# A change to a kernel

A Trainium2 kernel in raw Bass. Each change is traced through the code before it is run; then its result is given, and at the end why.

## The inputs

From the reference program:

~~~python
D_MODEL = 1024
BATCH = 1
SEQ = 1024
DEPTH = 1
CHUNK = 64
CONV_WIDTH = D_MODEL
CONV_GROUPS = 16
CONV_K = 3
LRU_WIDTH = D_MODEL
LRU_HEADS = 16
LRU_HEAD_DIM = LRU_WIDTH // LRU_HEADS
LRU_CONV_K = 4
LRU_C = 8.0
D_FF = ((-(-8 * D_MODEL // 3)) + 255) // 256 * 256
RMS_EPS = 1e-6
IN_WIDTHS = (CONV_WIDTH, CONV_WIDTH, CONV_WIDTH, LRU_WIDTH, LRU_WIDTH, D_MODEL, D_MODEL)
IN_TOTAL = sum(IN_WIDTHS)
SPLIT_POINTS = tuple(int(v) for v in np.cumsum(IN_WIDTHS)[:-1])
D_MIX = 2 * D_MODEL
SSD_WIDTH = D_MIX // 2
SSD_HEAD_DIM = 64
SSD_HEADS = SSD_WIDTH // SSD_HEAD_DIM
SSD_GROUPS = 2
SSD_STATE = 128
SSD_CONV = 4
SSD_XBC = SSD_WIDTH + 2 * SSD_GROUPS * SSD_STATE
ML_WIDTH = D_MIX - SSD_WIDTH
ML_HEADS = 8
ML_HEAD_DIM = ML_WIDTH // ML_HEADS
ML_CONV = 4
IN_COLS = (SSD_WIDTH + SSD_XBC + SSD_HEADS) + (4 * ML_WIDTH + 2 * ML_HEADS)
MOE_GROUPS = 4
EXPERTS_PER_GROUP = 8
N_EXPERTS = MOE_GROUPS * EXPERTS_PER_GROUP
TOP_K = 2
D_EXPERT = D_MODEL // 2
EPS = 1e-6
def setup_inputs(seed=0):
    out = dict(first_inputs(seed))
    for name, value in second_inputs(seed + 1).items():
        if name != "x":
            out[name + "_2"] = value
    return out
def setup_inputs(seed=0):
    import zlib
    import numpy as np
    out = dict(_drawn_inputs(seed))
    spreads = {}
    factors = {'lru_ba': 8.0,
     'lru_bx': 6.587,
     'gate_bias': 4.955,
     'ml_conv_b_2': 4.792,
     'ml_i_bias_2': 64.0,
     'ml_norm_w_2': 3.8,
     'router_g_b_2': 11.458,
     'router_e_b_2': 12.808,
     'norm_f_w_2': 8.193,
     'ssd_conv_b_2': 3.663,
     'ssd_norm_w_2': 4.361,
     'norm2_w_2': 3.383}
    for name, (base, spread) in spreads.items():
        noise = np.random.default_rng([zlib.crc32(name.encode()), seed]).standard_normal(out[name].shape)
        drawn = base * np.exp(spread * noise) if base else spread * noise
        out[name] = __import__('jax').numpy.asarray(drawn.astype(out[name].dtype))
    for name, factor in factors.items():
        out[name] = (out[name] * factor).astype(out[name].dtype)
    return out
~~~

## The kernel

This version passes the check below. Parts that the changes do not touch are left out, as marked.

~~~python
from contextlib import ExitStack
import concourse.bass as bass
from concourse import mybir
F32 = mybir.dt.float32
F32R = mybir.dt.float32r
I32 = mybir.dt.int32
U32 = mybir.dt.uint32
ACT = mybir.ActivationFunctionType
ALU = mybir.AluOpType
AX = mybir.AxisListType.X
P = 128
EPS = 1e-6
USED = []
def wait(eng, sem, value):
    if isinstance(value, int) and value <= 0:
        return
    eng.wait_ge(sem, value)
def steps(eng, n, body, end=None):
# ... lines 19 to 23 left out
    def __init__(self, eng, sem, per=0):
        self.eng, self.sem, self.per, self.base, self.n = eng, sem, per, 0, 0
# ... lines 26 to 30 left out
    def wait(self):
        self.eng.wait_ge(self.sem, self.base + self.n)
# ... lines 33 to 42 left out
    def sb(self, name, shape, dt=F32):
        return self.ctx.enter_context(self.nc.sbuf_tensor(name, shape, dt))
    def ps(self, name, shape, dt=F32):
        return self.ctx.enter_context(self.nc.psum_tensor(name, shape, dt))
    def sem(self, name):
        s = self.nc.alloc_semaphore(name)
        USED.append(s)
        return s
    def sems(self, name, n):
        return [self.sem(f"{name}{i}") for i in range(n)]
def recycle_semaphores(nc):
    nc.clear_and_free_semaphores(list(USED))
    nc.all_engine_barrier()
    USED.clear()
def f32(ap):
    return ap.bitcast(F32)
# ... lines 59 to 69 left out
def norm_parts(nc, c, tag, x_tm, gain_row, out_hl, x_dram=None, x_out=None, row_gain=None, rows_out=None, x_ready=None,
               turned=None):
# ... lines 72 to 89 left out
    s_x = c.sems(f"{tag}_x_loaded", tiles if x_dram is not None else 0)
# ... lines 91 to 99 left out
    s_hi = c.sem(f"{tag}_high")
    s_lo = c.sem(f"{tag}_low")
# ... lines 102 to 209 left out
def norm_transpose(nc, tag, x_tm, gain_row, out_hl, x_dram=None, x_out=None, row_gain=None):
# ... lines 211 to 256 left out
def mm3(nc, out, w_hl, x_hl, first, last):
    nc.tensor.matmul(out, w_hl[0], x_hl[0], start=first, stop=False)
    nc.tensor.matmul(out, w_hl[0], x_hl[1], start=False, stop=False)
    return nc.tensor.matmul(out, w_hl[1], x_hl[0], start=False, stop=last)
def first_mixers(nc, A, h_hl, scr):
    S, D = A.x.shape[1], A.x.shape[2]
    KT, FT, HALF = D // P, D // P, S // 2
# ... lines 264 to 270 left out
    with ExitStack() as ctx:
        c = Core(nc, ctx)
        stage = c.sb("m1_stage", [P, 3, KT, P])
        w_hl = [c.sb(f"m1_w_hl{s}", [P, 2, KT, P], F32R) for s in range(3)]
# ... lines 275 to 296 left out
        loaded = c.sems("m1_w_loaded", 3)
        s_hi, s_lo, s_mm = c.sem("m1_w_high"), c.sem("m1_w_low"), c.sem("m1_products")
# ... lines 299 to 309 left out
        w_v = A.w_in[0].rearrange("(k p) (j f m) -> p k j f m", p=P, m=P, f=FT)
# ... lines 311 to 517 left out
def merge_mixers(nc, A, scr, hl):
    S, D = A.x.shape[1], A.x.shape[2]
    KT, HALF = D // P, S // 2
    with ExitStack() as ctx:
# ... lines 522 to 527 left out
        stage = c.sb("mg_stage", [P, 2, KT, P])
        w_hl = [c.sb(f"mg_w_hl{s}", [P, 2, KT, P], F32R) for s in range(2)]
# ... lines 530 to 532 left out
        s_mm, s_read, s_sum, s_mh, s_ml = (c.sem("mg_products"), c.sem("mg_gated"), c.sem("mg_summed"),
                                                  c.sem("mg_high"), c.sem("mg_low"))
        block = ctx.enter_context(nc.Block(no_gpsimd_drain=True))
        w_v = [w[0].rearrange("(k p) (m n) -> p k m n", p=P, n=P) for w in (A.w_out_a, A.w_out_b)]
# ... lines 537 to 627 left out
def add_product(nc, tag, x_tm, hl, w_v, x_dram=None, norm=None):
    tiles, D = x_tm.shape[1], x_tm.shape[2]
    HALF, K = D // 2, hl.shape[2]
    NB, NS = 4, 4
    with ExitStack() as ctx:
        c = Core(nc, ctx)
        stage = c.sb(f"{tag}_stage", [P, NS, HALF])
        w_hl = [c.sb(f"{tag}_w_hl{h}", [P, 2, K, HALF], F32R) for h in range(2)]
        ps = [c.ps(f"{tag}_ps{b}", [P, HALF]) for b in range(NB)]
        s_w, s_x = c.sems(f"{tag}_w_loaded", NS), c.sem(f"{tag}_x_loaded")
        s_hi, s_lo, s_mm, s_add = c.sem(f"{tag}_w_high"), c.sem(f"{tag}_w_low"), c.sem(f"{tag}_products"), c.sem(f"{tag}_added")
# ... lines 639 to 711 left out
def feed_forward(nc, A, x_tm, hl):
    tiles, D = x_tm.shape[1], x_tm.shape[2]
    S = tiles * P
    KT, HALF = D // P, 512
# ... lines 716 to 718 left out
    NB = 4
    with ExitStack() as ctx:
# ... lines 721 to 730 left out
        s_hi, s_lo = c.sems("ff_w_high", 3), c.sems("ff_w_low", 3)
# ... lines 732 to 735 left out
        w_v = [w[0].rearrange("(k p) (f m) -> p k f m", p=P, m=P) for w in (A.w_ffn_gate, A.w_ffn_up)]
# ... lines 737 to 845 left out
def narrow_rows(nc, ps, w_hl, hl):
    KT, HALF = hl.shape[2], ps.shape[2]
# ... lines 848 to 855 left out
        last = nc.tensor.transpose(ps[:, t], rows[:, t * P:(t + 1) * P], ident[0:n, 0:n])
    return last
SSD_HEADS, SSD_GROUPS, ML_HEADS = 16, 2, 8
class Over:
    def __init__(self, nc, at, end):
        self.nc, self.at, self.end = nc, at, end
    def take(self, name, shape, dt=F32):
        n = 4
        for s in shape[1:]:
            n *= s
        t = self.nc.alloc_sbuf_tensor_at(name, shape, dt, offset=self.at)
        self.at += -(-n // 32) * 32
        assert self.at <= self.end, name
        return t
def projections(nc, A, x_tm, at, hl, scr):
    KT, S = hl.shape[2], hl.shape[3]
    T, D, HALF = S // P, KT * P, 512
    NB, NS, NH = 4, 4, 4
# ... lines 874 to 883 left out
    K = 4
# ... lines 885 to 890 left out
    with ExitStack() as ctx:
# ... lines 892 to 898 left out
        stage = c.sb("pj_stage", [P, NS, HALF])
        out = c.sb("pj_out", [P, NB, HALF])
        at_w = nc.sbuf_base
        w_hl = [c.sb(f"pj_w_hl{h}", [P, 2, KT, HALF], F32R) for h in range(2)]
        gone = Over(nc, at_w, nc.sbuf_base)
        s_w, s_ost = c.sems("pj_w_loaded", NS), c.sems("pj_out_stored", NB)
        s_hi, s_lo, s_mm, s_out = c.sem("pj_w_high"), c.sem("pj_w_low"), c.sem("pj_products"), c.sem("pj_out_ready")
# ... lines 906 to 914 left out
        c_w, c_st = c.sems("pc_w_loaded", 2), c.sems("pc_stored", 2)
# ... lines 916 to 918 left out
        upper, cum_rows = gone.take("gv_upper", [P, P]), gone.take("gv_cum_rows", [HS, S])
        neg_g, g_r = gone.take("gv_neg_g", [HM, S]), gone.take("gv_g", [HM, S])
        ps_cum = ps[0:HS, 1:3].rearrange("p a n -> p (a n)")
        s_up, s_pcum, s_cum, s_cumst = (c.sem(f"gv_{n}") for n in ("ones_set", "cum_summed", "cum_ready", "cum_stored"))
        gates = gone.take("gv_gates", [P, T, NG])
        bias, alog = gone.take("gv_bias", [P, NG]), gone.take("gv_alog", [P, HS])
        sgn = gone.take("gv_x", [P, T, HS + HM])
        t1, t2, t3, t4 = (gone.take(f"gv_t{n}", [P, T, HS + HM]) for n in range(4))
        ident = gone.take("gv_ident", [P, P])
        rows, ones = gone.take("gv_rows", [HM, 2, S]), gone.take("gv_ones", [HM, P])
        b_r, u_r = gone.take("gv_b", [HM, S]), gone.take("gv_u", [HM, S])
        m0 = gone.take("gv_m0", [HM, T + 1])
        e_in, e_out = gone.take("gv_e_in", [HM, 3, S]), gone.take("gv_e_out", [HM, 3, S])
# ... lines 932 to 935 left out
        s_gm, s_gr, s_gt = c.sem("pg_products"), c.sem("pg_rows_copied"), c.sem("pg_turned")
        s_in, s_id, s_ch, s_abs, s_e = (c.sem(f"gv_{n}") for n in ("loaded", "consts", "dve_chain", "abs_ready", "exp"))
# ... lines 938 to 943 stand in the diff
            for n in range(NH * KT):
                h, k = divmod(n, KT)
                wait(sp, s_lo, n - NS + 1)
                sp.dma_start(stage[:, n % NS], row_w[h][:, k]).then_inc(s_w[n % NS], 16)
# ... lines 948 to 960 left out
            sp.wait_ge(s_mm, NH * T)
            for row, off in ((A.ssd_dt_bias_2[0], 0), (A.ml_i_bias_2[0], HS), (A.ml_f_bias_2[0], HS + HM)):
                n = row.shape[0]
                sp.dma_start(bias[:, off:off + n], row.rearrange("(a n) -> a n", a=1).broadcast_to([P, n])).then_inc(s_in, 16)
            sp.dma_start(alog[:], A.ssd_a_log_2[0].rearrange("(a n) -> a n", a=1).broadcast_to([P, HS])).then_inc(s_in, 16)
# ... lines 966 to 971 stand in the diff
            on_pool(pool)
            stores(pool)
            for g in range(NH * T):
                h, t = divmod(g, T)
# ... lines 976 to 982 left out
            pool.wait_ge(s_mm, NH * T)
# ... lines 984 to 993 left out
            for f in range(NCOL):
                if f == 12:
                    pool.wait_ge(s_cum, 2)
                    pool.wait_ge(s_er, 1)
                    for n, src in ((0, neg_g[:]), (1, e_out[:, 0])):
                        pool.dma_start(scr.rows[:, n].rearrange("t h n -> h t n"),
                                       src.rearrange("h (t n) -> h t n", n=P)).then_inc(s_cumst, 16)
                    pool.dma_start(scr.cum.rearrange("t h n -> h t n"),
                                   cum_rows[:].rearrange("h (t n) -> h t n", n=P)).then_inc(s_cumst, 16)
# ... lines 1003 to 1007 left out
            for b in range(NB):
                pool.wait_ge(s_ost[b], 16 * (NH * T // NB))
            for b in range(2):
                pool.wait_ge(c_st[b], 16 * (NCOL // 2))
            pool.wait_ge(s_cumst, 48)
        @block.scalar
        def _(act):
            def w_high(n):
# ... lines 1016 to 1022 stand in the diff
                if g >= NB:
                    act.wait_ge(s_ost[g % NB], 16 * (g // NB))
                nc.scalar.activation(out[:, g % NB], ps[:, g % NB], ACT.Copy if g < 2 * T else ACT.Silu).then_inc(s_out, 1)
            def c_high(f):
# ... lines 1027 to 1029 left out
                nc.scalar.activation(cw_hl[b][:, 0], cstage[:, b], ACT.Copy).then_inc(c_hi, 1)
            def free_result(f):
                b = f % 2
                if f < 2:
                    act.wait_ge(s_ost[2 * b], 16 * (NH * T // NB))
                    act.wait_ge(s_ost[2 * b + 1], 16 * (NH * T // NB))
                else:
                    act.wait_ge(c_st[b], 16 * (f // 2))
            def read(f):
# ... lines 1039 to 1041 left out
                if f < NCV:
                    wait(act, c_conv, f - 1)
                    nc.scalar.activation(xb[b][:, K - 1:], pair, ACT.Copy).then_inc(c_read, 1)
# ... lines 1045 to 1070 left out
            for n in range(3):
                w_high(KT + n)
            for g in range(2, NH * T):
                h, t = divmod(g, T)
                if h + 1 < NH and not (h == 0 and t < 3):
                    w_high(KT * (h + 1) + t)
                row_out(g)
                if g == 3 * T:
                    act.wait_ge(s_gin, 32)
                    nc.scalar.activation(g_hl[:, 0], gstage[:], ACT.Copy).then_inc(s_gh, 1)
# ... lines 1081 to 1083 left out
            for f in range(1, NCOL):
# ... lines 1085 to 1088 left out
                    silu(f - 2)
                if f == 2:
                    act.wait_ge(s_abs, 1)
# ... lines 1092 to 1097 stand in the diff
            read(NCOL - 1)
        @block.vector
        def _(dve):
            v, ch = nc.vector, Chain(dve, s_ch)
            conv = Chain(dve, c_dv, K - 1)
            def w_low(n):
                h, k = divmod(n, KT)
                dve.wait_ge(s_hi, n + 1)
                v.tensor_tensor(w_hl[h % 2][:, 1, k], stage[:, n % NS], f32(w_hl[h % 2][:, 0, k]), ALU.subtract).then_inc(s_lo, 1)
            def c_low(f):
                b = f % 2
                dve.wait_ge(c_hi, f + 1)
                v.tensor_tensor(cw_hl[b][:, 1], cstage[:, b], f32(cw_hl[b][:, 0]), ALU.subtract).then_inc(c_lo, 1)
            def work(f):
                b = f % 2
# ... lines 1113 to 1122 left out
            wide = lambda ap: ap.unsqueeze(1).to_broadcast([P, T, ap.shape[1]])
# ... lines 1124 to 1126 left out
            def gate_sizes():
                dve.wait_ge(s_in, 64)
# ... lines 1129 to 1142 left out
            def gate_maxima(tiles):
                for k in tiles:
                    cut = slice(k * P, (k + 1) * P)
# ... lines 1146 to 1151 left out
                    ch.inc(v.scalar_tensor_tensor(e_in[:, 1, cut], b_r[:, cut], -1.0, g_r[:, cut], ALU.mult, ALU.subtract))
                    ch.link(v.tensor_scalar(e_in[:, 2, cut], u_r[:, cut], g_r[:, last], None, ALU.subtract))
            norm_x(dve, 0)
            for t in range(T):
# ... lines 1156 to 1161 left out
                if t < KT // 2:
                    w_low(2 * t)
                    w_low(2 * t + 1)
# ... lines 1165 to 1167 left out
            for n in range(KT, NH * KT):
                w_low(n)
            dve.wait_ge(s_gh, 1)
            v.tensor_tensor(g_hl[:, 1], gstage[:], f32(g_hl[:, 0]), ALU.subtract).then_inc(s_gl, 1)
# ... lines 1172 to 1174 left out
            dve.wait_ge(c_zero, 2)
            for f in range(1, NCOL):
# ... lines 1177 to 1182 stand in the diff
                    dve.wait_ge(s_id, 4)
                    gate_sizes()
# ... lines 1185 to 1205 left out
        def _(pe):
            def product(g):
# ... lines 1208 to 1212 left out
                for k in range(KT):
                    if t == 0:
                        pe.wait_ge(s_lo, h * KT + k + 1)
                    last = mm3(nc, ps[:, g % NB], (hl[:, 0, k, tok], hl[:, 1, k, tok]),
                               (w_hl[h % 2][:, 0, k], w_hl[h % 2][:, 1, k]), k == 0, k == KT - 1)
                last.then_inc(s_mm, 1)
# ... lines 1219 to 1236 left out
            for f in range(NCOL):
                column(f)
                if f == 0:
                    pe.wait_ge(s_gl, 1)
                    pe.wait_ge(s_out, NH * T)
# ... lines 1242 to 1246 left out
                elif f == 5:
                    pe.wait_ge(s_gate, 1)
                    for k in range(T):
                        cut = slice(k * P, (k + 1) * P)
                        nc.tensor.transpose(ps_r[:, 0, cut], gates[:, k, HS:HS + HM], ident[:])
                        last = nc.tensor.transpose(ps_r[:, 1, cut], t4[:, k, HS:], ident[:])
# ... lines 1253 to 1259 left out
                elif f == 10:
                    pe.wait_ge(s_er, 1)
                    for k in range(T):
                        cut = slice(k * P, (k + 1) * P)
                        for n in range(4):
# ... lines 1265 to 1303 stand in the diff
        (d_xdt, d_xdec, d_cb, d_m, d_y1, d_yb, d_y, d_st, d_ch, d_rs, d_n, d_yt, d_yl, d_add) = (
            c.sem(f"sd_dve_{n}") for n in ("xdt", "xdec", "cb", "m", "y1", "psB_read", "y", "state", "chain", "rstd", "normed",
                                           "yt", "low", "added"))
        (g_x, g_l, g_st) = (c.sem(f"sd_pool_{n}") for n in ("x", "causal", "state"))
# ... lines 1308 to 1315 stand in the diff
            return 5 * k + (6 if k + 1 < NC else 3) + j
        @block.sync
        def _(sp):
            def chunk_loads(k):
                if k >= 2:
# ... lines 1321 to 1327 stand in the diff
                    sp.wait_ge(d_y, k - 1)
                sp.dma_start(z[:, k % 2], scr.z[k]).then_inc(s_z[k % 2], 16)
# ... lines 1330 to 1341 stand in the diff
        def _(pool):
            nc.gpsimd.memset(upper[:], 1.0).then_inc(s_c0, 1)
            nc.gpsimd.memset(ident[:], 0.0).then_inc(s_c0, 1)
            nc.gpsimd.memset(after[:], 1.0).then_inc(s_c0, 1)
            nc.gpsimd.memset(neg[:], 0.0).then_inc(s_c0, 1)
            nc.gpsimd.memset(ones[:], 1.0).then_inc(s_c1, 1)
            nc.gpsimd.memset(eps[:], EPS).then_inc(s_c1, 1)
            pool.wait_ge(s_c0, 4)
            nc.gpsimd.affine_select(out=upper[:], in_=upper[:], compare_op=ALU.is_ge, fill=0.0, base=0, pattern=[[1, P]],
                                    channel_multiplier=-1).then_inc(s_c1, 1)
            nc.gpsimd.affine_select(out=neg[:], in_=neg[:], compare_op=ALU.is_ge, fill=-1e30, base=0, pattern=[[1, P]],
                                    channel_multiplier=-1).then_inc(s_c1, 1)
            nc.gpsimd.affine_select(out=after[:], in_=after[:], compare_op=ALU.is_gt, fill=0.0, base=0, pattern=[[-1, P]],
# ... lines 1355 to 1374 stand in the diff
                    pool.wait_ge(p_inter, k)
                    pool.wait_ge(d_st, k)
# ... lines 1377 to 1382 left out
        def _(act):
            def front(k):
# ... lines 1385 to 1387 left out
                for j in range(2):
                    n = front_use(k, j)
                    act.wait_ge(p_A, n + 1)
                    nc.scalar.activation(x_r[:, j * 512:(j + 1) * 512], psA[:, n % 2], ACT.Copy).then_inc(a_A, 1)
                n = front_use(k, 2)
                act.wait_ge(p_A, n + 1)
# ... lines 1394 to 1407 stand in the diff
            nc.scalar.activation(e3[:], sums, ACT.Exp).then_inc(a_e, 1)
            front(0)
# ... lines 1410 to 1417 stand in the diff
                    decay(k + 1, 0)
                act.wait_ge(d_y, k + 1)
                for g in range(G):
                    cut = slice(g * GW, (g + 1) * GW)
                    nc.scalar.activation(sq[:, cut], y[:, cut], ACT.Square, accum_out=ssq[:, g:g + 1]).then_inc(a_sq, 1)
                act.wait_ge(a_sq, G * (k + 1))
                wait(act, d_rs, k)
# ... lines 1425 to 1433 stand in the diff
        @block.vector
        def _(dve):
            v, ch = nc.vector, Chain(dve, d_ch)
            both = lambda ps: ps[:].rearrange("p a (h d) -> p (a h) d", d=HD)
            def inputs(k):
                dve.wait_ge(a_A, 3 * k + 2)
                wait(dve, p_in, k)
                v.tensor_tensor(heads(xdt[:]), heads(x_r[:]), per_head(scr.dt[:, k]), ALU.mult).then_inc(d_xdt, 1)
                dve.wait_ge(d_xdt, k + 1)
                wait(dve, p_state, k)
                v.tensor_tensor(heads(xdec[:]), heads(xdt[:]), per_head(e3[:, 1, k]), ALU.mult).then_inc(d_xdec, 1)
# ... lines 1445 to 1447 left out
                dve.wait_ge(d_cb, k + 1)
            def matrices(k, g):
# ... lines 1450 to 1460 stand in the diff
                for h in range(2):
# ... lines 1462 to 1476 stand in the diff
                    dve.wait_ge(p_A, result_use(k - 1, 1) + 1)
                    v.tensor_tensor(heads(y[:]), both(psC), per_head(e3[:, 0, k]), ALU.mult).then_inc(d_y1, 1)
# ... lines 1479 to 1486 left out
                ch.link(v.tensor_tensor(y[:], y[:], xd[:], ALU.add))
# ... lines 1488 to 1502 left out
                for g in range(G):
                    cut = slice(g * GW, (g + 1) * GW)
# ... lines 1505 to 1515 stand in the diff
                    dve.wait_ge(p_A, n + 1)
                    v.tensor_tensor(yt[:, 4 * j:4 * j + 4], quad(n), norm[:, 4 * j:4 * j + 4].unsqueeze(2).to_broadcast([P, 4, P]),
                                    ALU.mult).then_inc(d_yt, 1)
                dve.wait_ge(a_yh, k + 1)
                v.tensor_tensor(yh[:, 1], yt[:], f32(yh[:, 0]), ALU.subtract).then_inc(d_yl, 1)
            add(NC - 1)
        @block.tensor
        def _(pe):
# ... lines 1524 to 1530 left out
            def take(n):
                if n >= 2:
                    pe.wait_ge(*readers[n - 2])
            def front(k):
                b = k % 2
                pe.wait_ge(s_xbc[b], 16 * (k // 2 + 1))
                for j in range(2):
                    n = front_use(k, j)
                    take(n)
                    for t in range(4):
                        last = nc.tensor.transpose(quad(n)[:, t], xbc[:, b, 4 * j + t], ident[:])
                    last.then_inc(p_A, 1)
                n = front_use(k, 2)
                take(n)
                for g in range(G):
                    last = nc.tensor.transpose(psA[:, n % 2, g * P:(g + 1) * P], xbc[:, b, XT + g], ident[:])
                last.then_inc(p_A, 1)
            def c_times_b(k):
                b = k % 2
                wait(pe, d_yb, k)
                for g in range(G):
                    last = mm(cbt[:, g], xbc[:, b, XT + g], xbc[:, b, XT + G + g], start=True, stop=True)
                last.then_inc(p_cb, 1)
# ... lines 1554 to 1565 stand in the diff
                pe.wait_ge(d_n, G * (k + 1))
                for j in range(2):
                    n = result_use(k, j)
                    take(n)
# ... lines 1570 to 1572 left out
            pe.wait_ge(s_c1, 6)
# ... lines 1574 to 1578 left out
            for k in range(NC):
                b = k % 2
                if k:
                    pe.wait_ge(d_st, k)
                    for g in range(G):
                        last = mm(psC[:, g], xbc[:, b, XT + G + g], state[:, g * GW:(g + 1) * GW], start=True, stop=True)
                    last.then_inc(p_inter, 1)
                pe.wait_ge(d_xdt, k + 1)
                for h in range(H):
                    if h % HG == 0:
                        pe.wait_ge(d_m, G * k + h // HG + 1)
# ... lines 1590 to 1605 left out
def mlstm_chunks(nc, A, x_tm, hl, scr):
    NC, H, D = scr.T, ML_HEADS, P
    SCALE = float(D) ** -0.5
    W, KT = H * D, hl.shape[2]
    V1 = D + 1
    TRIPLES = [(0, 3), (3, 6), (6, 8)]
    NJ, QH, HALF, NS = len(TRIPLES), 4, 512, 4
    NE, NGR = A.router_e_w_2.shape[2], A.router_g_w_2.shape[2]
    NL = NE + NGR
    with ExitStack() as ctx:
        c = Core(nc, ctx)
        neg, ident, last_row, eps = c.sb("ml_neg", [P, P]), c.sb("ml_ident", [P, P]), c.sb("ml_last_row", [P, P]), c.sb("ml_eps", [P, 1])
# ... lines 1618 to 1623 left out
        yh = c.sb("ml_y_hl", [P, 2, H, P], F32R)
# ... lines 1625 to 1630 left out
        xn, hrow, stage = later[:, 0], later[:, 1], later[:].rearrange("p a (b n) -> p (a b) n", n=HALF)
# ... lines 1632 to 1642 left out
        (s_c0, s_c1, s_ones, s_par, s_gr) = (c.sem(f"ml_{n}") for n in ("const_steps", "consts", "ones", "params", "gain_rows_loaded"))
        s_qk, s_v, s_rows = (c.sems(f"ml_{n}_loaded", 2) for n in ("qk", "v", "rows_g"))
        s_o, s_inter = c.sem("ml_o_loaded"), c.sem("ml_rows_inter_loaded")
        s_w, s_whi, s_wlo, s_wlp = c.sems("w1_w_loaded", NS), c.sem("w1_w_high"), c.sem("w1_w_low"), c.sem("w1_w_low_by_pool")
# ... lines 1647 to 1656 left out
        w_v = A.w_out_2[0].rearrange("(k p) n -> p k n", p=P)[:, KT:]
        NW = 2 * KT
# ... lines 1659 to 1758 left out
        def _(act):
# ... lines 1760 to 1764 left out
            def w_high(n):
                h, k = divmod(n, KT)
                act.wait_ge(s_w[n % NS], 16 * (n // NS + 1))
                nc.scalar.activation(hl[:, 0, k, h * HALF:(h + 1) * HALF], stage[:, n % NS], ACT.Copy).then_inc(s_whi, 1)
# ... lines 1769 to 1818 left out
        def _(dve):
# ... lines 1820 to 1859 left out
            def score(k, g):
                hs = slice(g * QH, (g + 1) * QH)
# ... lines 1862 to 1865 left out
            def key(k, g):
                hs = slice(g * QH, (g + 1) * QH)
# ... lines 1868 to 1877 left out
            def w_low(n):
                h, k = divmod(n, KT)
                cut = slice(h * HALF, (h + 1) * HALF)
                dve.wait_ge(s_whi, n + 1)
                v.tensor_tensor(hl[:, 1, k, cut], stage[:, n % NS], f32(hl[:, 0, k, cut]), ALU.subtract).then_inc(s_wlo, 1)
            def add(k, h):
                dve.wait_ge(p_w1, 2 * k + h + 1)
                dst = x_tm[:, k, h * HALF:(h + 1) * HALF]
                v.tensor_tensor(dst, dst, ps_w[:], ALU.add).then_inc(d_add, 1)
# ... lines 1887 to 1900 left out
            def gated(k):
                dve.wait_ge(s_o, 16 * (k + 1))
                wait(dve, a_yh, k)
                for j in range(2):
                    n = uses[f"y{j}", k]
                    hs = slice(j * QH, (j + 1) * QH)
# ... lines 1907 to 1955 left out
        def _(pe):
# ... lines 1957 to 1965 left out
            def take(n):
                if n >= 2:
                    pe.wait_ge(*readers[n - 2])
                return n
# ... lines 1970 to 2009 left out
            def out_product(k, h):
                cut = slice(h * HALF, (h + 1) * HALF)
# ... lines 2012 to 2061 left out
def route(nc, A, hl, scr, c, block, mem):
    T, KT = scr.T, hl.shape[2]
# ... lines 2064 to 2067 left out
    before, ones, ident = c.sb("rt_before", [P, P]), c.sb("rt_ones", [P, P]), mem.ident
# ... lines 2069 to 2087 left out
    s_c, s_c0, s_cf = c.sem("rt_consts"), c.sem("rt_const_steps"), c.sem("rt_const_copies")
# ... lines 2089 to 2216 left out
class Room:
    def __init__(self, ap):
        self.ap, self.at = ap, 0
    def take(self, shape):
        n = 1
        for s in shape:
            n *= s
        ap = self.ap[:, self.at:self.at + n]
        self.at += n
        assert self.at <= self.ap.shape[1]
        if len(shape) == 1:
            return ap
        if len(shape) == 2:
            return ap.rearrange("p (a b) -> p a b", b=shape[1])
        return ap.rearrange("p (a b c) -> p a b c", b=shape[1], c=shape[2])
def expert_memory(c, A, hl):
    NE, D, F = A.exp_w_gate_2.shape[1:]
    KT, FT, NU, NS = D // P, F // P, 12, 6
    mem = Names()
    mem.stage = c.sb("ex_stage", [P, NS, D])
    old = hl[:].rearrange("p a k s -> p (a k s)")
    mem.w_hl = [c.sb(f"ex_w_hl{u}", [P, 2, D], F32R)[:] for u in range(4)]
    mem.w_hl += [old[:, 2 * D * u:2 * D * (u + 1)].rearrange("p (a n) -> p a n", a=2) for u in range(NU - 4)]
    mem.xg = c.sb("ex_rows", [P, 2, D])
    at = c.nc.sbuf_base
# ... lines 2242 to 2251 left out
def experts(nc, A, scr, c, block, mem):
    NE, D, F = A.exp_w_gate_2.shape[1:]
    KT, FT, NU, NS = D // P, F // P, 12, 6
    PAIRS = 2 * scr.T * P
    assert NE % 2 == 0 and F == 512 and D == 1024
    stage, w_hl, xg, xs_hl = mem.stage, mem.w_hl, mem.xg, mem.xs_hl
    silu, act_f, a_hl, ys, ident = mem.silu, mem.act_f, mem.a_hl, mem.ys, mem.ident
    ps_g, ps_u, ps_a, ps_d, ps_x = mem.ps_g, mem.ps_u, mem.ps_a, mem.ps_d, mem.ps_x
    s_w, s_row, s_st = c.sems("ex_w_loaded", NS), c.sems("ex_rows_gathered", 2), c.sems("ex_ys_stored", 2)
    s_hi, s_lo, s_use = c.sem("ex_w_high"), c.sem("ex_w_low"), c.sem("ex_w_used")
# ... lines 2262 to 2264 left out
    def number(e, u):
        at = e + 1 if u >= 8 else e
        if isinstance(at, int) and at in (0, NE):
# ... lines 2268 to 2275 left out
    def loads(e, u):
        if isinstance(e, int):
            return 16 * (number(e, u) // NS + 1)
        at = e + 1 if u >= 8 else e
# ... lines 2280 to 2305 left out
    def main():
# ... lines 2307 to 2328 left out
        def _(act):
# ... lines 2330 to 2336 left out
            def step(i, last=False):
                for b in range(2):
# ... lines 2339 to 2342 left out
                    end, first = last and b == 1, isinstance(e, int) and e == 0
# ... lines 2344 to 2382 left out
        def _(dve):
# ... lines 2384 to 2387 left out
            def step(i, last=False):
                for b in range(2):
# ... lines 2390 to 2394 left out
                    end, first = last and b == 1, isinstance(e, int) and e == 0
# ... lines 2396 to 2470 left out
def further_tiles(nc, A, scr):
    NE, D, F = A.exp_w_gate_2.shape[1:]
    KT, FT, NX = D // P, F // P, scr.NX
    PAIRS = 2 * scr.T * P
    with ExitStack() as ctx:
        c = Core(nc, ctx)
        stage = c.sb("fx_stage", [P, 4, D])
        w_hl = c.sb("fx_w_hl", [P, 2, 4, D], F32R)
# ... lines 2479 to 2486 left out
        s_w, s_hi, s_lo, s_use = c.sem("fx_w_loaded"), c.sem("fx_w_high"), c.sem("fx_w_low"), c.sem("fx_w_used")
# ... lines 2488 to 2539 left out
        def _(dve):
            v = nc.vector
            dve.sem_inc(s_lo, 1)
            def body(j):
# ... lines 2544 to 2555 left out
                v.tensor_tensor(a_hl[:, 1], ps_a[:], f32(a_hl[:, 0]), ALU.subtract).then_inc(s_al, 1)
            for_tiles(dve, body)
        @block.tensor
        def _(pe):
            pe.sem_inc(s_use, 1)
            pe.wait_ge(s_id, 1)
            def body(j):
# ... lines 2563 to 2567 left out
                for r, ps in enumerate((ps_g, ps_u)):
                    pe.wait_ge(s_lo, 3 * j + r + 2)
# ... lines 2570 to 2578 left out
                pe.wait_ge(s_lo, 3 * j + 4)
# ... lines 2580 to 2586 left out
def combine(nc, A, scr, x_tm, out):
    T, D, NB = scr.T, A.x.shape[2], 4
    with ExitStack() as ctx:
# ... lines 2590 to 2594 left out
        s_y = c.sems("cb_gathered", NB)
        s_g, s_eps, s_a, s_x, s_sq, s_std, s_rs, s_res = (c.sem(f"cb_{n}") for n in (
            "gain_loaded", "eps_ready", "first_added", "added", "squared", "std_ready", "rstd_ready", "result"))
        s_st = c.sems("cb_stored", 2)
        block = ctx.enter_context(nc.Block(no_gpsimd_drain=True))
        @block.sync
        def _(sp):
            sp.dma_start(rowg[:], A.norm_f_w_2.rearrange("(a n) -> a n", a=1).broadcast_to([P, D])).then_inc(s_g, 16)
            def rows(t):
                wait(sp, s_x, t - NB + 1)
# ... lines 2605 to 2618 left out
        def _(act):
            act.wait_ge(s_eps, 1)
            for t in range(T):
                act.wait_ge(s_x, t + 1)
# ... lines 2623 to 2626 left out
        def _(dve):
            v = nc.vector
            def add(t):
                dve.wait_ge(s_y[t % NB], 16 * (t // NB + 1))
                v.scalar_tensor_tensor(x_tm[:, t], y[:, t % NB, 0], scr.gate[:, 0, t:t + 1], x_tm[:, t], ALU.mult, ALU.add).then_inc(s_a, 1)
                dve.wait_ge(s_a, t + 1)
                v.scalar_tensor_tensor(x_tm[:, t], y[:, t % NB, 1], scr.gate[:, 1, t:t + 1], x_tm[:, t], ALU.mult, ALU.add).then_inc(s_x, 1)
# ... lines 2634 to 2645 left out
def routed_experts(nc, A, scr, hl):
    with ExitStack() as ctx:
        c = Core(nc, ctx)
        mem = expert_memory(c, A, hl)
        block = ctx.enter_context(nc.Block(no_gpsimd_drain=True))
        chosen = route(nc, A, hl, scr, c, block, mem)
        ahead, main = experts(nc, A, scr, c, block, mem)
# ... lines 2653 to 2659 stand in the diff
    scr = Names()
    scr.T, scr.NX = T, 2 * T - 1
    scr.NT = NE + 2 * T
    dram = lambda name, shape, dt=F32: nc.dram_tensor(f"scratch_{name}", shape, dt).ap()
    scr.ya, scr.yb, scr.sga, scr.sgb = (dram(n, [KT, P, S]) for n in ("y_a", "y_b", "gate_a", "gate_b"))
    scr.o, scr.cum = dram("o", [T, P, ML_HEADS, P]), dram("cum", [T, SSD_HEADS, P])
    scr.rows = dram("ml_rows", [T, 2, ML_HEADS, P])
    NGR = A.router_g_w_2.shape[2]
    scr.gl = ctx.enter_context(nc.sbuf_tensor("group_logits", [P, T, NGR], F32))
    scr.el = ctx.enter_context(nc.sbuf_tensor("expert_logits", [P, T, NE], F32))
    scr.z, scr.v = dram("silu_z", [T, P, D]), dram("v", [T, P, D])
    scr.xbc, scr.qk = dram("xbc", [T, P, 12, P]), dram("qk", [T, P, 2 * ML_HEADS, P])
    scr.x4, scr.h = dram("x4", [S, D]), dram("h", [S, D])
    scr.ys = dram("ys", [2 * S, D])
    scr.gate = ctx.enter_context(nc.sbuf_tensor("pair_gates", [P, 2, T], F32))
    scr.row = ctx.enter_context(nc.sbuf_tensor("pair_rows", [P, scr.NT], U32))
    scr.lst = ctx.enter_context(nc.sbuf_tensor("expert_rows", [P, scr.NT], U32))
    scr.more = ctx.enter_context(nc.sbuf_tensor("further_tiles", [P, scr.NX + 1], I32))
    return scr
def program(nc, A, out):
# ... lines 2680 to 2691 stand in the diff
            scr.cols = right("ml_cols", [P, T, 4, ML_HEADS])
            at = nc.sbuf_base
            with nc.sbuf_tensor("x_rows2", [P, T, KT * P], F32) as x_tm:
                add_product(nc, "wo", x_tm, hl, A.w_o[0].rearrange("(k p) n -> p k n", p=P), x_dram=A.x[0],
# ... lines 2696 to 2708 stand in the diff
_INS = ["x", "ln1_g", "w_in", "conv_a_w", "conv_b_w", "conv_b_b", "lru_wa", "lru_ba", "lru_wx", "lru_bx",
        "lru_lambda", "w_out_a", "w_out_b", "gate_bias", "w_o", "ln2_g", "w_ffn_gate", "w_ffn_up",
        "w_ffn_down", "final_g", "norm1_w_2", "w_in_2", "ssd_conv_w_2", "ssd_conv_b_2", "ssd_dt_bias_2",
        "ssd_a_log_2", "ssd_d_2", "ssd_norm_w_2", "ml_conv_w_2", "ml_conv_b_2", "ml_i_bias_2", "ml_f_bias_2",
        "ml_norm_w_2", "w_out_2", "norm2_w_2", "router_g_w_2", "router_g_b_2", "router_e_w_2", "router_e_b_2",
# ... lines 2714 to 2731 left out
~~~

## The check

Each version is built for the chip and then run in the instruction-level simulator with its race detector on. The run must end, and the outputs must be finite and agree with the reference within bounds. A version can fail by a data race, a semaphore race, a deadlock, NaN or inf, wrong values, a read of memory that it has not written, or a refusal by the build. The simulator fills memory that was never written with NaN and refuses most reads of bytes that still belong to an earlier tile.

## Change 1, to the kernel above

~~~diff
--- before.py
+++ after.py
@@ -938,6 +938,9 @@
         s_gate, s_t, s_er, s_t2 = c.sem("gv_gates_ready"), c.sem("gv_rows_turned"), c.sem("gv_rows_exp"), c.sem("gv_cols_turned")
         s_rows, s_gv = c.sem("gv_rows_ready"), c.sem("gv_cols_ready")
         block = ctx.enter_context(nc.Block(no_gpsimd_drain=True))
+        w2_v = A.w_out_2[0].rearrange("(k p) n -> p k n", p=P)
+        W2_FROM, N_ROW = 13, NH * KT
+        w2_of = {W2_FROM + m: N_ROW + m for m in range(2 * KT)}
         @block.sync
         def _(sp):
             loads(sp)
@@ -966,6 +969,11 @@
             for f in range(2, NCOL):
                 sp.wait_ge(c_lo, f - 1)
                 sp.dma_start(cstage[:, f % 2], col_w(f)).then_inc(c_w[f % 2], 16)
+                if f in w2_of:
+                    n = w2_of[f]
+                    h, k = divmod(n - N_ROW, KT)
+                    sp.wait_ge(s_lo, n - NS + 1)
+                    sp.dma_start(stage[:, n % NS], w2_v[:, k, h * HALF:(h + 1) * HALF]).then_inc(s_w[n % NS], 16)
         NPAR = 16 * (2 * (K + 1) + 1)
         @block.gpsimd
         def _(pool):
@@ -1016,7 +1024,9 @@
                 h, k = divmod(n, KT)
                 act.wait_ge(s_w[n % NS], 16 * (n // NS + 1))
                 if h >= 2:
-                    act.wait_ge(s_mm, (h - 1) * T)
+                    act.wait_ge(s_mm, min(h - 1, NH) * T)
+                if n == N_ROW:
+                    act.wait_ge(s_cumst, 48)
                 nc.scalar.activation(w_hl[h % 2][:, 0, k], stage[:, n % NS], ACT.Copy).then_inc(s_hi, 1)
             def row_out(g):
                 act.wait_ge(s_mm, g + 1)
@@ -1092,6 +1102,8 @@
                     nc.scalar.activation(t1[:], t1[:], ACT.Exp, scale=-1.0).then_inc(s_e, 1)
                     act.wait_ge(s_in, 64)
                     nc.scalar.activation(alog[:], alog[:], ACT.Exp).then_inc(s_e, 1)
+                if f in w2_of:
+                    w_high(w2_of[f])
                 if f == 9:
                     act.wait_ge(s_rows, 1)
                     nc.scalar.activation(e_out[:], e_in[:], ACT.Exp).then_inc(s_er, 1)
@@ -1177,6 +1189,8 @@
                 if f >= 2:
                     c_low(f)
                 work(f - 1)
+                if f in w2_of:
+                    w_low(w2_of[f])
                 if f == 1:
                     gate_rows()
                 elif f == 2:
@@ -1265,39 +1279,42 @@
                             src = rows[:, 0, cut] if n == 0 else e_out[:, n - 1, cut]
                             last = nc.tensor.transpose(ps_c[:, k, n], src, ident[0:HM, 0:HM])
                     last.then_inc(s_t2, 1)
+    return at_w
 def identity(nc, pool, s_done, s_step, ident, steps_before=2):
     nc.gpsimd.memset(ident, 0.0).then_inc(s_step, 1)
     pool.wait_ge(s_step, steps_before + 1)
     nc.gpsimd.affine_select(out=ident, in_=ident, compare_op=ALU.not_equal, fill=1.0, base=0, pattern=[[-1, P]],
                             channel_multiplier=1).then_inc(s_done, 1)
-def ssd_chunks(nc, A, x_tm, hl, scr):
+def ssd_chunks(nc, A, x_tm, at_hl, at_w2, scr):
     NC, H, G, W = scr.T, SSD_HEADS, SSD_GROUPS, 1024
     HG, HD, XT = H // G, W // H, W // P
-    GW, HALF, NS = W // G, 512, 4
+    GW, HALF = W // G, 512
     with ExitStack() as ctx:
         c = Core(nc, ctx)
+        old = Over(nc, at_hl, at_hl + 16 * W * 4)
+        kept = Over(nc, at_w2, at_w2 + 16 * W * 4)
+        w2 = [kept.take(f"w2_hl{h}", [P, 2, XT, HALF], F32R) for h in range(2)]
         upper, ident, ones, after = (c.sb(f"sd_{n}", [P, P]) for n in ("upper", "ident", "ones", "after"))
         neg = c.sb("sd_neg", [P, P])
         d_row, norm, eps = c.sb("sd_d", [P, H]), c.sb("sd_norm", [P, XT]), c.sb("sd_eps", [P, 1])
         e3 = c.sb("sd_e3", [P, 3, NC, H])
         ncum = c.sb("sd_neg_cum", [P, NC, H])
-        xbc, z = c.sb("sd_xbc", [P, 2, XT + 2 * G, P]), c.sb("sd_z", [P, 2, W])
-        cum_l = c.sb("sd_cum_l", [P, H, P])
-        x_r, xdt, xdec, xd = (c.sb(f"sd_{n}", [P, W]) for n in ("x", "xdt", "xdec", "xd"))
+        xbc, z = old.take("sd_xbc", [P, 2, XT + 2 * G, P]), old.take("sd_z", [P, 2, W])
+        cum_l = old.take("sd_cum_l", [P, H, P])
+        x_r, xdt, xdec, xd = (old.take(f"sd_{n}", [P, W]) for n in ("x", "xdt", "xdec", "xd"))
         b_r, cbm = c.sb("sd_b", [P, G, P]), c.sb("sd_cb", [P, G, P])
-        lt = c.sb("sd_l", [P, 2, H, P])
+        lt = old.take("sd_l", [P, 2, H, P])
         state = c.sb("sd_state", [P, W])
         y, sq = c.sb("sd_y", [P, W]), c.sb("sd_sq", [P, W])
         ssq, std, rstd = c.sb("sd_ssq", [P, G]), c.sb("sd_std", [P, G]), c.sb("sd_rstd", [P, G])
         yt, yh = c.sb("sd_yt", [P, XT, P]), c.sb("sd_y_hl", [P, 2, XT, P], F32R)
-        stage = c.sb("w2_stage", [P, NS, HALF])
+        assert nc.sbuf_base <= at_w2
         psA, psB, psC, psD = (c.ps(f"sd_ps{n}", [P, 2, 512]) for n in "ABCD")
         sums = psD[:, 0, 0:3 * NC * H].rearrange("p (n k h) -> p n k h", n=3, h=H)
         cbt = psB[:, 0, 0:G * P].rearrange("p (g n) -> p g n", g=G)
         quad = lambda n: psA[:, n % 2].rearrange("p (h n) -> p h n", n=P)
-        (s_in, s_c0, s_c1, s_c2, s_x) = (c.sem(f"sd_{n}") for n in ("loaded", "const_steps", "consts", "ones_ready", "x_loaded"))
+        (s_in, s_nm, s_c0, s_c1, s_x) = (c.sem(f"sd_{n}") for n in ("d_loaded", "norm_loaded", "const_steps", "consts", "x_loaded"))
         s_xbc, s_z, s_cum = c.sems("sd_xbc_loaded", 2), c.sems("sd_z_loaded", 2), c.sem("sd_cum_loaded")
-        s_w, s_whi, s_wlo = c.sems("w2_w_loaded", NS), c.sem("w2_w_high"), c.sem("w2_w_low")
         (p_sums, p_A, p_cb, p_in, p_inter, p_state, p_w2) = (
             c.sem(f"sd_pe_{n}") for n in ("sums", "psA_written", "cb", "intra", "inter", "state", "out"))
         (a_e, a_A, a_l, a_sq, a_std, a_yh) = (c.sem(f"sd_act_{n}") for n in ("exps", "psA_read", "decay", "squares", "std", "high"))
@@ -1308,8 +1325,6 @@
         block = ctx.enter_context(nc.Block(no_gpsimd_drain=True))
         heads = lambda ap: ap.rearrange("p (h d) -> p h d", d=HD)
         per_head = lambda ap: ap.unsqueeze(2).to_broadcast([P, H, HD])
-        w_v = A.w_out_2[0].rearrange("(k p) n -> p k n", p=P)
-        NW = 2 * XT
         def front_use(k, j):
             return j if k == 0 else 5 * k - 2 + j
         def result_use(k, j):
@@ -1321,7 +1336,7 @@
                     sp.wait_ge(p_state, k - 1)
                 sp.dma_start(xbc[:, k % 2], scr.xbc[k]).then_inc(s_xbc[k % 2], 16)
                 if k >= 1:
-                    sp.wait_ge(g_l, k)
+                    sp.wait_ge(g_l, G * k)
                 sp.dma_start(cum_l[:].rearrange("p h n -> p (h n)"),
                              scr.cum[k].rearrange("(a h) n -> a (h n)", a=1).broadcast_to([P, H * P])).then_inc(s_cum, 16)
                 if k >= 2:
@@ -1330,12 +1345,8 @@
             chunk_loads(0)
             sp.dma_start(d_row[:], A.ssd_d_2[0].rearrange("(a n) -> a n", a=1).broadcast_to([P, H])).then_inc(s_in, 16)
             with nc.allow_non_contiguous_dma(reason="gain column layout"):
-                sp.dma_start(norm[:], A.ssd_norm_w_2[0].rearrange("(k p) -> p k", p=P)).then_inc(s_in, 16)
+                sp.dma_start(norm[:], A.ssd_norm_w_2[0].rearrange("(k p) -> p k", p=P)).then_inc(s_nm, 16)
             chunk_loads(1)
-            for n in range(NW):
-                h, k = divmod(n, XT)
-                wait(sp, s_wlo, n - NS + 1)
-                sp.dma_start(stage[:, n % NS], w_v[:, k, h * HALF:(h + 1) * HALF]).then_inc(s_w[n % NS], 16)
             for k in range(2, NC):
                 chunk_loads(k)
         @block.gpsimd
@@ -1355,20 +1366,23 @@
                                     channel_multiplier=1).then_inc(s_c1, 1)
             nc.gpsimd.affine_select(out=ident[:], in_=ident[:], compare_op=ALU.not_equal, fill=1.0, base=0,
                                     pattern=[[-1, P]], channel_multiplier=1).then_inc(s_c1, 1)
-            pool.dma_start(x_tm[:], scr.x4.rearrange("(t p) d -> p t d", p=P)).then_inc(s_x, 16)
             def causal(k):
                 pool.wait_ge(s_cum, 16 * (k + 1))
                 wait(pool, p_in, k - 1)
-                nc.gpsimd.tensor_tensor(lt[:, k % 2], cum_l[:], neg[:].unsqueeze(1).to_broadcast([P, H, P]),
-                                        ALU.add).then_inc(g_l, 1)
+                for g in range(G):
+                    hs = slice(g * HG, (g + 1) * HG)
+                    nc.gpsimd.tensor_tensor(lt[:, k % 2, hs], cum_l[:, hs], neg[:].unsqueeze(1).to_broadcast([P, HG, P]),
+                                            ALU.add).then_inc(g_l, 1)
             def skip(k):
                 pool.wait_ge(a_A, 3 * k + 2)
                 wait(pool, d_y, k)
                 nc.gpsimd.tensor_tensor(heads(xd[:]), heads(x_r[:]), per_head(d_row[:]), ALU.mult).then_inc(g_x, 1)
             pool.wait_ge(s_c1, 6)
             causal(0)
-            pool.wait_ge(s_in, 32)
+            pool.wait_ge(s_in, 16)
             skip(0)
+            pool.dma_start(x_tm[:], scr.x4.rearrange("(t p) d -> p t d", p=P)).then_inc(s_x, 16)
+            pool.wait_ge(d_m, G)
             causal(1)
             for k in range(NC):
                 if k:
@@ -1394,14 +1408,10 @@
                 wait(act, p_state, k)
                 nc.scalar.activation(b_r[:].rearrange("p g n -> p (g n)"), psA[:, n % 2, 0:G * P], ACT.Copy).then_inc(a_A, 1)
             def decay(k, g):
-                act.wait_ge(g_l, k + 1)
+                act.wait_ge(g_l, G * k + g + 1)
                 for h in range(g * HG, (g + 1) * HG):
                     last = nc.scalar.activation(lt[:, k % 2, h], lt[:, k % 2, h], ACT.Exp, bias=ncum[:, k, h:h + 1])
                 last.then_inc(a_l, 1)
-            def w_high(n):
-                h, k = divmod(n, XT)
-                act.wait_ge(s_w[n % NS], 16 * (n // NS + 1))
-                nc.scalar.activation(hl[:, 0, k, h * HALF:(h + 1) * HALF], stage[:, n % NS], ACT.Copy).then_inc(s_whi, 1)
             act.wait_ge(s_c1, 6)
             act.wait_ge(p_sums, 1)
             nc.scalar.activation(ncum[:], sums[:, 0], ACT.Copy, scale=-1.0).then_inc(a_e, 1)
@@ -1410,8 +1420,6 @@
             act.wait_ge(a_e, 2)
             decay(0, 0)
             decay(0, 1)
-            for n in range(XT):
-                w_high(n)
             for k in range(NC):
                 if k + 1 < NC:
                     front(k + 1)
@@ -1425,9 +1433,6 @@
                 nc.scalar.activation(std[:], ssq[:], ACT.Sqrt, scale=1.0 / GW, bias=eps[:]).then_inc(a_std, 1)
                 if k + 1 < NC:
                     decay(k + 1, 1)
-                if k == 0:
-                    for n in range(XT, NW):
-                        w_high(n)
                 act.wait_ge(d_yt, 2 * k + 2)
                 wait(act, p_w2, 2 * k)
                 nc.scalar.activation(yh[:, 0], yt[:], ACT.Copy).then_inc(a_yh, 1)
@@ -1450,11 +1455,6 @@
                 dve.wait_ge(a_l, G * k + g + 1)
                 m = lt[:, k % 2, g * HG:(g + 1) * HG]
                 v.tensor_tensor(m, m, cbm[:, g].unsqueeze(1).to_broadcast([P, HG, P]), ALU.mult).then_inc(d_m, 1)
-            def w_low(n):
-                h, k = divmod(n, XT)
-                cut = slice(h * HALF, (h + 1) * HALF)
-                dve.wait_ge(s_whi, n + 1)
-                v.tensor_tensor(hl[:, 1, k, cut], stage[:, n % NS], f32(hl[:, 0, k, cut]), ALU.subtract).then_inc(s_wlo, 1)
             def add(k):
                 if k == 0:
                     dve.wait_ge(s_x, 16)
@@ -1462,15 +1462,12 @@
                     dve.wait_ge(p_w2, 2 * k + h + 1)
                     dst = x_tm[:, k, h * HALF:(h + 1) * HALF]
                     v.tensor_tensor(dst, dst, psD[:, h], ALU.add).then_inc(d_add, 1)
-            dve.wait_ge(s_in, 32)
             dve.wait_ge(s_c1, 6)
             dve.wait_ge(a_e, 2)
             inputs(0)
             c_by_b(0)
             matrices(0, 0)
             matrices(0, 1)
-            for n in range(XT):
-                w_low(n)
             for k in range(NC):
                 if k:
                     dve.wait_ge(p_inter, k)
@@ -1505,11 +1502,10 @@
                     v.tensor_scalar(y[:, cut], y[:, cut], rstd[:, g:g + 1], None, ALU.mult).then_inc(d_n, 1)
                 if k + 1 < NC:
                     matrices(k + 1, 1)
-                if k == 0:
-                    for n in range(XT, NW):
-                        w_low(n)
+                if k:
+                    add(k - 1)
                 else:
-                    add(k - 1)
+                    dve.wait_ge(s_nm, 16)
                 wait(dve, a_yh, k)
                 for j in range(2):
                     n = result_use(k, j)
@@ -1554,12 +1550,9 @@
             def out_product(k):
                 pe.wait_ge(d_yl, k + 1)
                 for h in range(2):
-                    cut = slice(h * HALF, (h + 1) * HALF)
-                    if k == 0:
-                        pe.wait_ge(s_wlo, XT * (h + 1))
                     wait(pe, d_add, 2 * (k - 1) + h + 1)
                     for t in range(XT):
-                        last = mm3(nc, psD[:, h], (yh[:, 0, t], yh[:, 1, t]), (hl[:, 0, t, cut], hl[:, 1, t, cut]),
+                        last = mm3(nc, psD[:, h], (yh[:, 0, t], yh[:, 1, t]), (w2[h][:, 0, t], w2[h][:, 1, t]),
                                    t == 0, t == XT - 1)
                     last.then_inc(p_w2, 1)
             def result(k):
@@ -2653,7 +2646,6 @@
         ahead()
         chosen()
         main()
-    recycle_semaphores(nc)
 def scratch(nc, ctx, A):
     S, D, NE = A.x.shape[1], A.x.shape[2], A.router_e_w_2.shape[2]
     T, KT = S // P, D // P
@@ -2680,12 +2672,12 @@
     T, KT = A.x.shape[1] // P, A.x.shape[2] // P
     with ExitStack() as ctx:
         scr = scratch(nc, ctx, A)
+        at_hl = nc.sbuf_base
         hl = ctx.enter_context(nc.sbuf_tensor("h_hl", [P, 2, KT, A.x.shape[1]], F32R))
         with nc.sbuf_tensor("x_rows", [P, T, KT * P], F32) as x_tm:
             norm_transpose(nc, "n1", x_tm, A.ln1_g[0], hl, x_dram=A.x[0])
         first_mixers(nc, A, hl, scr)
         merge_mixers(nc, A, scr, hl)
-        recycle_semaphores(nc)
         with ExitStack() as mixers:
             right = lambda name, shape: mixers.enter_context(nc.sbuf_tensor(name, shape, F32, side="right"))
             scr.dt, scr.adt = right("dt", [P, T, SSD_HEADS]), right("adt", [P, T, SSD_HEADS])
@@ -2696,13 +2688,11 @@
                             norm=("n2", A.ln2_g[0], {}))
                 feed_forward(nc, A, x_tm, hl)
                 recycle_semaphores(nc)
-                projections(nc, A, x_tm, at, hl, scr)
-            recycle_semaphores(nc)
+                at_w2 = projections(nc, A, x_tm, at, hl, scr)
             x_tm = ctx.enter_context(nc.sbuf_tensor("x_rows3", [P, T, KT * P], F32))
-            ssd_chunks(nc, A, x_tm, hl, scr)
+            ssd_chunks(nc, A, x_tm, at_hl, at_w2, scr)
             recycle_semaphores(nc)
             mlstm_chunks(nc, A, x_tm, hl, scr)
-        recycle_semaphores(nc)
         routed_experts(nc, A, scr, hl)
         further_tiles(nc, A, scr)
         combine(nc, A, scr, x_tm, out[0])
~~~

### Trace

1. The diff, in order.
 - projections, setup: adds `w2_v` and `w2_of`, mapping f=13..28 to n=32..47.
 - sync: one stage load per such f, on `s_w[n % NS]`, after `s_lo`.
 - scalar: `w_high` takes `min(h - 1, NH) * T` and waits for `s_cumst` 48 at n=32; it is called in the column loop. vector: `w_low` likewise.
 - projections returns `at_w`.
 - ssd_chunks: seven names move into the old `h_hl` bytes. `w2` names the bytes at `at_w2`; stage, `s_w`, `s_whi`, `s_wlo` go; `s_in` splits into `s_in` and `s_nm`; `g_l` counts G per chunk; the x_tm load moves; pool waits for `d_m` G.
 - program: four `recycle_semaphores` calls go.

2. Do all sixteen rows load? The scratch holds 12 xbc tiles, 16 qk tiles and 8 o tiles, which points to NCOL = 36, above f=28; NCOL's own line is left out. n=32 gives h=4, k=0, `w_hl[0]`; n=39 is `w_hl[0]`, k=7; n=40 is h=5, `w_hl[1]`, k=0; n=47 is k=7. The source index uses n-32, so half 0 goes to `w_hl[0]` and half 1 to `w_hl[1]`. The mapping is right.

3. Stage slots. n=32 uses slot 0 after `s_lo` >= 29, met by the first phase. n=36 at f=17 waits `s_lo` >= 33, given by `w_low(32)` at f=13. n=47 waits for 44, given at f=24. `s_w` reaches 128 after 32 rows, and n=32 waits 16*(8+1)=144; n=47 waits 192. Each slot has one load in flight, so no increment of another load can fill the count. The stage allocation is separate in the printed lines.

4. Overwrite of weights. For h=4 the wait is 3*T, covering products of h=2, the last user of `w_hl[0]`. For h=5 it is min(4,4)*T = 32 products, covering h=3. Closed.

5. Overwrite of the gate tensors in `gone`. By bytes from `at_w`: upper 0, cum_rows 512, neg_g 4608, g_r 8704, gates 12800, bias, alog, sgn, t1..t4, ident at 17856, rows 18368..26560, ones, b_r 27072, u_r 31168, m0, e_in 35328, e_out 47616..59904. All of them lie under the two weight buffers. The DMA readers are the three stores, each adding 16 to `s_cumst`; the scalar wait of 48 is the full count. The DVE's writes follow `s_hi`, so they inherit it.

6. PE readers of `ident`, `rows`, `e_out`: the last printed use is the f==10 branch, after `column(10)`. The scalar engine's `read` at f=13 concerns a later column, and TensorE completes matmuls in program order by the Trainium skill's TensorE page. The f==5 branch is older. DVE gate work feeding `e_in` ends before `s_rows`, which scalar awaits at f==9. The DVE's final column work sits in left-out lines.

7. Can the wait for 48 deadlock? Pool reaches its f==12 block after storing column 11. The scalar engine calls `silu(f - 2)`, column 11, at f=13 ahead of `w_high`. Pool then has `s_cum` and `s_er` from earlier and issues the stores. No cycle. One column earlier, scalar would have waited with column 11 undone; 13 is just late enough.

8. DVE at f=13 waits `s_hi` >= 33 after `work(12)`. Scalar's f=13 work depends on DVE work of earlier iterations, in the printed part. SP at f waits `c_lo` f-1, and DVE passes that before `w_low(f)`. No cycle.

9. Bytes in ssd. Old region: xbc 12288, z 8192, cum_l 8192, four rows 16384, lt 16384; total 61440 of 65536. `at_hl` is read just before `h_hl` is allocated, so it is its start if the allocator adds no padding; the scratch tiles are multiples of 32 bytes. Kept: 2*32768 = 65536, exactly the bound; the second tile begins where `w_hl[1]` began.

10. Do new tiles reach `at_w2`? The remaining sd tiles come to about 31.5 KB after x_rows3. Before `at_w` stand stage and out, 16 KB, plus left-out allocations after x_rows2. The sum cannot be formed; the assert decides it at build time.

11. Who writes `w2`? `pj_w_hl` is written by scalar and DVE in projections, and nothing printed writes there before `out_product`. x_rows3 starts where x_rows2 did, below it. The values are already the high and low parts in F32R at the same addresses. The block end separates them; consecutive blocks such as first_mixers and merge_mixers already reuse memory without a recycle.

12. `g_l`: causal(k) adds 2. decay(k,g) waits 2k+g+1, the matching half. SP before cum_l of chunk k waits 2k, meaning both halves of k-1. The `g_l` increments are on one queue, and each covers its own read. The Trainium skill's GPSIMD page makes an instruction complete only when all eight cores are done. Closed.

13. The new `d_m` >= G wait: matrices(0,0) and (0,1) give 2. They need a_l from decay(0), `g_l` 1 and 2, and the cb product, none from causal(1). SP's chunk 1 load needs `g_l` 2. Chunk 2 needs 4, after causal(1). It moves on.

14. Parameters. d_row is read by pool after `s_in` 16. norm is read by DVE in the yt multiply, and the k==0 `else` waits `s_nm` 16. x_tm is still guarded by `s_x` in add(0). The `s_c1` count: ones, eps, upper, neg, after, ident make 6. `s_c2` goes, and no printed line uses it.

15. mlstm, route, experts, further and combine together are larger, but the printed allocations do not point past the limit; the exact sum is partly unseen. The full names are distinct, and no reused number remains uncleared.

16. Weighing: the riskiest access is the first w2 write over cum_rows, closed by `act.wait_ge(s_cumst, 48)` at n=32. What remains open is space below `at_w2` and the semaphore total, neither shown to fail. The forecast is that the version passes.

Verdict before the run: it passes the check (chance of passing: 76 in 100).

### Result

The version read memory that it had not written, or went out of bounds.

~~~text
RuntimeError: Attempt to read data for sbuf tensor w2_hl0_10552 (id: 128) accessed memory that's potentially conflicting with
  - pj_w_hl0 (line 44, 
~~~

## Trying a fix

The message, cut after `line 44`, refuses a read through `w2_hl0` of bytes that still belong to `pj_w_hl0`; 44 is the allocation line in `sb`. In `projections`, rows n = 32 to 47 are written by `w_high` and `w_low` through `w_hl`, so both buffers claim those bytes. In `ssd_chunks`, `kept.take` makes new tensors at the same addresses; nothing writes through them before `out_product` reads `w2[h]`. Step 11 matched addresses and values but not ownership. The change's `kept` and `w2` lines set it off. The writes must go through the tensors that are read: allocating these in `projections`, as `gv_` tiles are, also avoids using `w_hl` after its context closes. `w_low` reads the high part, so it needs the same tensors. The printed `old` tiles are written before being read.

~~~diff
--- before.py
+++ after.py
@@ -902,4 +902,7 @@
         w_hl = [c.sb(f"pj_w_hl{h}", [P, 2, KT, HALF], F32R) for h in range(2)]
         gone = Over(nc, at_w, nc.sbuf_base)
+        w2_room = Over(nc, at_w, gone.end)
+        w2_hl = [w2_room.take(f"w2_hl{h}", [P, 2, KT, HALF], F32R) for h in range(2)]
+        w_of = lambda h: (w_hl if h < NH else w2_hl)[h % 2]
         s_w, s_ost = c.sems("pj_w_loaded", NS), c.sems("pj_out_stored", NB)
         s_hi, s_lo, s_mm, s_out = c.sem("pj_w_high"), c.sem("pj_w_low"), c.sem("pj_products"), c.sem("pj_out_ready")
@@ -1028,5 +1031,5 @@
                 if n == N_ROW:
                     act.wait_ge(s_cumst, 48)
-                nc.scalar.activation(w_hl[h % 2][:, 0, k], stage[:, n % NS], ACT.Copy).then_inc(s_hi, 1)
+                nc.scalar.activation(w_of(h)[:, 0, k], stage[:, n % NS], ACT.Copy).then_inc(s_hi, 1)
             def row_out(g):
                 act.wait_ge(s_mm, g + 1)
@@ -1116,5 +1119,5 @@
                 h, k = divmod(n, KT)
                 dve.wait_ge(s_hi, n + 1)
-                v.tensor_tensor(w_hl[h % 2][:, 1, k], stage[:, n % NS], f32(w_hl[h % 2][:, 0, k]), ALU.subtract).then_inc(s_lo, 1)
+                v.tensor_tensor(w_of(h)[:, 1, k], stage[:, n % NS], f32(w_of(h)[:, 0, k]), ALU.subtract).then_inc(s_lo, 1)
             def c_low(f):
                 b = f % 2
@@ -1280,5 +1283,5 @@
                             last = nc.tensor.transpose(ps_c[:, k, n], src, ident[0:HM, 0:HM])
                     last.then_inc(s_t2, 1)
-    return at_w
+    return at_w, w2_hl
 def identity(nc, pool, s_done, s_step, ident, steps_before=2):
     nc.gpsimd.memset(ident, 0.0).then_inc(s_step, 1)
@@ -1286,5 +1289,5 @@
     nc.gpsimd.affine_select(out=ident, in_=ident, compare_op=ALU.not_equal, fill=1.0, base=0, pattern=[[-1, P]],
                             channel_multiplier=1).then_inc(s_done, 1)
-def ssd_chunks(nc, A, x_tm, at_hl, at_w2, scr):
+def ssd_chunks(nc, A, x_tm, at_hl, at_w2, w2, scr):
     NC, H, G, W = scr.T, SSD_HEADS, SSD_GROUPS, 1024
     HG, HD, XT = H // G, W // H, W // P
@@ -1293,6 +1296,4 @@
         c = Core(nc, ctx)
         old = Over(nc, at_hl, at_hl + 16 * W * 4)
-        kept = Over(nc, at_w2, at_w2 + 16 * W * 4)
-        w2 = [kept.take(f"w2_hl{h}", [P, 2, XT, HALF], F32R) for h in range(2)]
         upper, ident, ones, after = (c.sb(f"sd_{n}", [P, P]) for n in ("upper", "ident", "ones", "after"))
         neg = c.sb("sd_neg", [P, P])
@@ -2689,7 +2690,7 @@
                 feed_forward(nc, A, x_tm, hl)
                 recycle_semaphores(nc)
-                at_w2 = projections(nc, A, x_tm, at, hl, scr)
+                at_w2, w2 = projections(nc, A, x_tm, at, hl, scr)
             x_tm = ctx.enter_context(nc.sbuf_tensor("x_rows3", [P, T, KT * P], F32))
-            ssd_chunks(nc, A, x_tm, at_hl, at_w2, scr)
+            ssd_chunks(nc, A, x_tm, at_hl, at_w2, w2, scr)
             recycle_semaphores(nc)
             mlstm_chunks(nc, A, x_tm, hl, scr)
~~~

Rows 32 to 47 give h = 4 and 5, so `w_of` picks `w2_hl[0]` and `w2_hl[1]`, the tensors that `out_product` reads. Addresses, waits and counts are unchanged: two tiles of 32768 bytes fill the 65536 from `at_w`, adding no space. The failing run reached a `w2` read, so the build and the space assert had passed. What remains is a race or wrong value later, in left-out lines; passing is likelier than not. Chance of passing: 80 in 100.

The patched version passed the check.

The run confirms that the check accepts `out_product` reading rows that `w_of(h)` wrote through `w2_hl`, and that no fault behind the first one stops the run; the version was not run on a chip. Addresses, waits and values are as before, so the patch settles ownership for the checker and changes nothing that the program computes. It adds no order and keeps the whole change; the printed code shows no further place to mend.

## Why change 1 failed

The deciding rule is the stated check: most reads of bytes that still belong to an earlier tile are refused, the matmul read of `w2[h]` in `out_product` among them, whatever values they hold. Before the change these lines were protected, because `w_high` and `w_low` of `ssd_chunks` wrote the rows through `hl` and `out_product` read them through `hl`. By the code a chip would read the intended weights in both versions, so only the checker objects; not run on a chip.

The trace in hindsight. Step 11 went wrong. It asked "Who writes `w2`?" and closed on "the same addresses", assuming that a write under one tensor serves a read under another. The printed lines showed that the tensors read were made only in `ssd_chunks`, after `projections` had returned, and that no engine named them as an output. That was enough to forecast a refused read.

Step 11 also leaned on earlier blocks reusing memory. That argument orders accesses but does not settle ownership.

Step 16 then called the write over `cum_rows` the riskiest access. Its wait on `s_cumst` stands unchanged in the patched version, while the new tensors for `w2` were the open risk. The space below `at_w2`, which step 16 left open, was no fault: the assert stands in the patched version too. The byte offsets in step 5 and the semaphore values in step 3 recount correctly. The "roughly 100" semaphores of step 15 were an estimate with no count shown. Step 1 miscounts twice, without effect on the failure: eight names, not seven, move into the old `h_hl` bytes (`xbc`, `z`, `cum_l`, `x_r`, `xdt`, `xdec`, `xd` and `lt`), and of the four removed `recycle_semaphores` calls three stood in `program` and one in `routed_experts`.

To carry over. When a change hands data from one phase to the next by address, check that the bytes were last written through the tensor that is read. Equal bytes under an earlier tensor's name do not satisfy a checker that tracks ownership.
